# A change to a kernel

A Trainium2 kernel in raw Bass. Each change is traced through the code before it is run; then its result is given, and at the end why.

## The inputs

From the reference program:

~~~python
D_MODEL = 1024
BATCH = 1
SEQ = 512
DEPTH = 1
CHUNK = 64
MIX_WIDTH = D_MODEL
POOL_WIDTH = MIX_WIDTH // 2
POOL_WINDOWS = (2, 4, 8, 16)
POOL_GROUPS = len(POOL_WINDOWS)
POOL_GROUP_DIM = POOL_WIDTH // POOL_GROUPS
ATTN_WIDTH = MIX_WIDTH - POOL_WIDTH
HEAD_DIM = 64
N_Q_HEADS = ATTN_WIDTH // HEAD_DIM
N_KV_HEADS = 2
GQA_GROUP = N_Q_HEADS // N_KV_HEADS
KV_WIDTH = N_KV_HEADS * HEAD_DIM
WINDOW = 128
WINDOW_CHUNKS = max(1, int(round(WINDOW / CHUNK)))
IN_WIDTH = POOL_WIDTH + ATTN_WIDTH + 2 * KV_WIDTH
PEER_HEADS = 8
PEER_NKEYS = 128
PEER_EXPERTS = PEER_NKEYS * PEER_NKEYS
PEER_TOPK = 16
PEER_QDIM = 256
PEER_HALF = PEER_QDIM // 2
PEER_TOKEN_BLOCK = 128
PLE_DIM = 256
LN_EPS = 1e-5
DEEPNORM_ALPHA = (2.0 * DEPTH) ** 0.25
DEEPNORM_BETA = (8.0 * DEPTH) ** -0.25
kernel_name = "hybrid_pool_swa_peer_deepnorm"
_drawn_inputs = setup_inputs
def setup_inputs(seed: int = 0) -> dict:
    key = jax.random.key(seed)
    ks = jax.random.split(key, 24)
    f32 = jnp.float32
    D = D_MODEL
    nrm = lambda k, shape, sc: jax.random.normal(k, shape, f32) * sc
    return {
        "x": nrm(ks[0], (BATCH, SEQ, D), 1.0),
        "p": nrm(ks[1], (DEPTH, BATCH, SEQ, PLE_DIM), 1.0),
        "ln_in_g": 1.0 + nrm(ks[2], (D,), 0.02),
        "ln_in_b": nrm(ks[3], (D,), 0.02),
        "w_in": nrm(ks[4], (DEPTH, D, IN_WIDTH), D ** -0.5),
        "pool_w": nrm(ks[5], (DEPTH, POOL_GROUPS, POOL_GROUP_DIM, POOL_GROUP_DIM), POOL_GROUP_DIM ** -0.5),
        "pool_scale": 1.0 + nrm(ks[6], (DEPTH, POOL_WIDTH), 0.02),
        "attn_sinks": nrm(ks[7], (DEPTH, N_Q_HEADS), 0.5),
        "w_o": nrm(ks[8], (DEPTH, MIX_WIDTH, D), MIX_WIDTH ** -0.5 * DEEPNORM_BETA),
        "ln1_g": 1.0 + nrm(ks[9], (DEPTH, D), 0.02),
        "ln1_b": nrm(ks[10], (DEPTH, D), 0.02),
        "peer_wq": nrm(ks[11], (DEPTH, D, PEER_HEADS * PEER_QDIM), D ** -0.5),
        "peer_subkeys": nrm(ks[12], (DEPTH, PEER_HEADS, 2, PEER_NKEYS, PEER_HALF), PEER_HALF ** -0.5),
        "peer_u": nrm(ks[13], (DEPTH, PEER_EXPERTS, D), D ** -0.5),
        "peer_v": nrm(ks[14], (DEPTH, PEER_EXPERTS, D), DEEPNORM_BETA),
        "ple_w": nrm(ks[15], (DEPTH, PLE_DIM, D), PLE_DIM ** -0.5 * DEEPNORM_BETA),
        "ple_gate_w": nrm(ks[16], (DEPTH, D, D), D ** -0.5),
        "ple_gate_b": nrm(ks[17], (DEPTH, D), 0.01),
        "ln2_g": 1.0 + nrm(ks[18], (DEPTH, D), 0.02),
        "ln2_b": nrm(ks[19], (DEPTH, D), 0.02),
    }
def setup_inputs(seed=0):
    import zlib
    import numpy as np
    out = dict(_drawn_inputs(seed))
    spreads = {}
    factors = {'pool_scale': 2.742,
     'attn_sinks': 18.644,
     'ple_gate_b': 57.938,
     'ln2_g': 8.472,
     'ln2_b': 8.285}
    for name, (base, spread) in spreads.items():
        noise = np.random.default_rng([zlib.crc32(name.encode()), seed]).standard_normal(out[name].shape)
        drawn = base * np.exp(spread * noise) if base else spread * noise
        out[name] = __import__('jax').numpy.asarray(drawn.astype(out[name].dtype))
    for name, factor in factors.items():
        out[name] = (out[name] * factor).astype(out[name].dtype)
    return out
~~~

## The kernel

This version passes the check below. Parts that the changes do not touch are left out, as marked.

~~~python
from contextlib import ExitStack
import numpy as np
import concourse.bass as bass
from concourse import mybir
F32 = mybir.dt.float32
F16 = mybir.dt.float16
U32 = mybir.dt.uint32
ALU = mybir.AluOpType
ACT = mybir.ActivationFunctionType
AX = mybir.AxisListType
P = 128
D = 1024
T = 512
TT = T // P
ND = TT - 1
TD = ND * P
KD = D // P
HALF = 512
CHUNK = 64
# ... lines 20 to 25 left out
HEADS = 8
K = 16
NKEY = 128
N_IN, N_O, N_Q, N_G, N_U = 10, 8, 16, 8, 128
COLUMNS = ("k", "v", "q0", "q1", "u0", "q2", "u1", "q3", "u2", "u3")
# ... lines 31 to 37 left out
RING = 4
SPLIT_AHEAD = 2
LOAD_AHEAD = 6
S_ACT = 16.0
S_W = 256.0
S_V = 16.0
S_G = 64.0
ALPHA = 2.0 ** 0.25
EPS = 1e-5
# ... lines 47 to 50 left out
U_GATES = TD // 8
U_KEPT = 8
POOL_FIRST, POOL_TILES = T_Q + SPLIT_AHEAD, N_Q + N_G + U_TOPK + U_SOFTMAX
U_EARLY = U_TOPK + U_SOFTMAX + U_GATES + U_KEPT
N_BOTH = N_U - U_EARLY
T_BOTH = T_U + U_EARLY
T_LATE = T_BOTH + 2 * N_BOTH
N_LATE = U_EARLY
T_ALL = T_LATE + N_LATE
STORED = (N_LATE - U_KEPT) // 4
EIGHTS = N_BOTH // 8
# ... lines 62 to 65 left out
HK = HEADS * K
ROW_RING = 4
KEPT_DOTS = 8
EIGHT_DOTS = (24, 24, 24)
EIGHT_SUMS = (24, 24)
assert U_GATES + KEPT_DOTS + sum(EIGHT_DOTS) == HK and sum(EIGHT_SUMS) + N_LATE - 8 == HK
assert len(EIGHT_DOTS) + len(EIGHT_SUMS) == EIGHTS and N_LATE % 8 == 0
# ... lines 73 to 79 stand in the diff
    return i % 4 if stage else (0, 1, 2, 3, 5, 6, 7, 0)[i]
def norm_batch(stage, i):
    return 0 if stage == 0 else 1 + TT * (stage - 1) + i
class Tile:
    def __init__(self, c, k=0, it=0):
        self.c, self.k, self.it = c, k, it
        self.n = c + k * it if k else c
        self.slot = c % RING
        self.round = c // RING + (k // RING) * it if k else c // RING
    def plus(self, d):
        return Tile(self.c + d, self.k, self.it)
    @property
    def scale(self):
        is_v = self.c >= T_LATE - 2 or T_BOTH + 3 <= self.c and (self.c - T_BOTH) % 2 == 1
        return S_V if is_v else S_W
class Tally:
    def __init__(self, eng, sem):
        self.eng, self.sem, self.count, self.turns = eng, sem, 0, 0
    def mark(self, instruction):
        instruction.then_inc(self.sem, 1)
        self.count += 1
    def settle(self):
        self.eng.wait_ge(self.sem, self.turns + self.count)
    def link(self, instruction):
        self.mark(instruction)
        self.settle()
def at_least(eng, sem, value):
    if isinstance(value, int) and value <= 0:
        return
    eng.wait_ge(sem, value)
def layer(nc, tiles, u_rows, v_rows, x, ple_in, ple_w, norms, gate_b, small, pool_w, subkeys, alibi, ident, iota_oh, iota_k,
# ... lines 111 to 113 left out
    with ExitStack() as ctx:
        def sb(name, shape, dt=F32):
            return ctx.enter_context(nc.sbuf_tensor(name, shape, dt))
        def sem(name):
            return ctx.enter_context(nc.semaphore(name))
        bank = ctx.enter_context(nc.psum_tensor("bank", [P, 8, HALF], F32))
        raw = sb("raw", [P, RING, D])
        cut = sb("cut", [P, RING, 2, D], F16)
        hn = sb("hn", [P, TT, D])
        hT = sb("hT", [P, 2, KD, T], F16)
        norm_rows = sb("norm_rows", [P, 2, D])
        gate_b_row = sb("gate_b_row", [P, D])
        stats = sb("stats", [P, TT, 12])
        moments = sb("moments", [P, TT, 2])
        word = sb("word", [P, 1])
        variance = sb("variance", [P, TT])
        std = sb("std", [P, TT])
        rstd = sb("rstd", [P, TT])
        newton = sb("newton", [P, TT])
        shift = sb("shift", [P, TT])
# ... lines 134 to 206 left out
        sparse_sum = ple_gate[:, 2 * ND:, :].rearrange("p a n -> p (a n)")
# ... lines 208 to 224 left out
        weight_cut = part([RING, 2, TD], F16)
        ident_in, small_in, consts_in, tables_in, ple_loaded, subkeys_in, norms_in = (sem(n) for n in (
            "ident_in", "small_in", "consts_in", "tables_in", "ple_loaded", "subkeys_in", "norms_in"))
        x_in = [sem(f"x_in{t}") for t in range(TT)]
        tile_in = [sem(f"tile_in{s}") for s in range(RING)]
        hi_cut, lo_cut, tile_used = sem("hi_cut"), sem("lo_cut"), sem("tile_used")
        raw_scaled = sem("raw_scaled")
        columns_out = sem("columns_out")
        stats_done, rstd_done, norm_done = sem("stats_done"), sem("rstd_done"), sem("norm_done")
        shift_done, centred, rows_scaled = sem("shift_done"), sem("centred"), sem("rows_scaled")
        turned, turned_hi, turned_lo = sem("turned"), sem("turned_hi"), sem("turned_lo")
        gained_by_dve, gained_by_act = sem("gained_by_dve"), sem("gained_by_act")
        pads_zero, v_turned, v_band_done = sem("pads_zero"), sem("v_turned"), sem("v_band_done")
        s_done, s_out, max_done, exp_done, probs_done = (sem(n) for n in (
            "s_done", "s_out", "max_done", "exp_done", "probs_done"))
        probs_turned, probs_T_done, pv_done, o_hi, o_lo = (sem(n) for n in (
            "probs_turned", "probs_T_done", "pv_done", "o_hi", "o_lo"))
        pool_d_done, pool_prod, pool_own, scale_done, y_hi, y_lo = (sem(n) for n in (
            "pool_d_done", "pool_prod", "pool_own", "scale_done", "y_hi", "y_lo"))
        mix_done, resid_done = sem("mix_done"), sem("resid_done")
        scores_done, scores_out = sem("scores_done"), sem("scores_out")
        ple_prod, ple_out, gate_prod, gate_lin, gate_biased, gate_sig, gated, ple_added = (sem(n) for n in (
            "ple_prod", "ple_out", "gate_prod", "gate_lin", "gate_biased", "gate_sig", "gated", "ple_added"))
        rows_in = [sem(f"rows_in{s}") for s in range(ROW_RING)]
        ids_done, rows_used, dots_done, dots_gelu = (sem(n) for n in (
            "ids_done", "rows_used", "dots_done", "dots_gelu"))
        picks_done, gate_shift, gate_exp, gates_done = (sem(n) for n in (
            "picks_done", "gate_shift", "gate_exp", "gates_done"))
        rows_turned, rows_idx, rows_hi, rows_done = (sem(n) for n in (
            "rows_turned", "rows_idx", "rows_hi", "rows_done"))
        onehot_done, gates_prod, gates_out = sem("onehot_done"), sem("gates_prod"), sem("gates_out")
        gelu_stored = [sem(f"gelu_stored{s}") for s in range(VG)]
        gates_stored = [sem(f"gates_stored{s}") for s in range(2)]
        gates_loaded = [sem(f"gates_loaded{s}") for s in range(2)]
        gelu_loaded = [sem(f"gelu_loaded{s}") for s in range(2)]
# ... lines 260 to 265 stand in the diff
        def _(sp):
            def load(t):
                at_least(sp, lo_cut, t.plus(1 - RING).n)
                src = tiles[t.n] if isinstance(t.n, int) else tiles[bass.ds(t.n, 1)].rearrange("a p n -> (a p) n")
                sp.dma_start(raw[:, t.slot, :], src).then_inc(tile_in[t.slot], 16)
            def store_gelu(group, slot, expert):
                sp.wait_ge(columns_out, N_IN + N_Q + 1 + expert)
                dst = gelu_dram[group, :, slot, :] if isinstance(group, int) else \
                    gelu_dram[bass.ds(group, 1), :, slot, :].rearrange("a p t -> (a p) t")
                sp.dma_start(dst, gelu_out[:, slot, :]).then_inc(gelu_stored[slot], 16)
            def load_gates(group, first, parity):
                at_least(sp, weight_done, VG * (group - 1))
                sp.dma_start(gates_in[:, parity],
                             gates_dram[:, :, bass.ds(first, VG), :].rearrange("c p e t -> p c e t")
                             ).then_inc(gates_loaded[parity], 16)
            def load_gelu(group, parity):
                src = gelu_dram[group] if isinstance(group, int) else \
                    gelu_dram[bass.ds(group, 1)].rearrange("a p e t -> (a p) e t")
                sp.dma_start(gelu_in[:, parity], src).then_inc(gelu_loaded[parity], 16)
            def load_norms(stage):
                at_least(sp, norm_done, TT * stage)
                sp.dma_start(norm_rows[:], norms[stage].partition_broadcast(P)).then_inc(norms_in, 16)
            for t in range(TT):
                sp.dma_start(hn[:, t, :], x[t * P:(t + 1) * P, :]).then_inc(x_in[t], 16)
            sp.dma_start(ident_sb[:], ident).then_inc(ident_in, 16)
            sp.dma_start(small_sb[:], small).then_inc(small_in, 16)
# ... lines 292 to 294 left out
            sp.dma_start(alibi_sb, alibi).then_inc(consts_in, 16)
            sp.dma_start(pool_w_sb, pool_w).then_inc(consts_in, 16)
            load(Tile(3))
            load_norms(0)
            sp.dma_start(ple_in_sb, ple_in).then_inc(ple_loaded, 16)
            sp.dma_start(ple_w_sb, ple_w).then_inc(ple_loaded, 16)
            sp.dma_start(iota_oh_sb[:], iota_oh).then_inc(tables_in, 16)
            sp.dma_start(iota_k_sb[:], iota_k).then_inc(tables_in, 16)
            sp.dma_start(gate_b_row[:], gate_b.partition_broadcast(P)).then_inc(tables_in, 16)
# ... lines 304 to 307 left out
            sp.wait_ge(resid_done, 8)
            sp.dma_start(subkeys_sb, subkeys).then_inc(subkeys_in, 16)
# ... lines 310 to 345 left out
            for s in range(2):
                sp.wait_ge(gates_stored[s], 16 * (GCH // 2))
# ... lines 348 to 362 left out
            for j in range(VG):
                sp.wait_ge(gelu_stored[j], 16 * STORED)
# ... lines 365 to 372 left out
            def late(e):
                fixed = isinstance(e, int)
                for j in range(8):
                    t = Tile(T_LATE + 8 * e + j) if fixed else Tile(T_LATE + j, 8, e)
                    if not fixed or t.n + LOAD_AHEAD < T_ALL:
                        load(t.plus(LOAD_AHEAD))
                    if j % 4 == 1 and not fixed:
                        s = j // 4
                        load_gates(2 * EIGHTS + 2 * e + s + 2, VG * (2 * e + s + 2), s)
                        load_gelu(2 * e + s + 2, s)
                    elif j % 4 == 1 and 2 * e + j // 4 + 2 < N_LATE // VG:
                        s = j // 4
                        load_gates(2 * EIGHTS + 2 * e + s + 2, VG * (2 * e + s + 2), s)
            with sp.Fori(0, N_LATE // 8 - 2) as e:
# ... lines 387 to 406 stand in the diff
                nc.gpsimd.tensor_tensor(hn[:, t, :], hn[:, t, :], norm_rows[:, 0, :], ALU.mult).then_inc(rows_scaled, 1)
                pool.wait_ge(rows_scaled, t + 1)
                nc.gpsimd.tensor_tensor(hn[:, t, :], hn[:, t, :], norm_rows[:, 1, :], ALU.add).then_inc(norm_done, 1)
            pool.wait_ge(pads_zero, 3)
            pool.wait_ge(consts_in, 16 * 2)
            for g in range(GROUPS):
                pool.wait_ge(columns_out, IN_SBUF[f"u{g}"])
                u = pool_u[:, g, :]
                cur, start, step, bufs = u, 0, 1, [pool_a, pool_b]
                while step < WINDOWS[g]:
                    start += step
                    nxt = bufs[0]
                    bufs.reverse()
                    own.link(nc.gpsimd.tensor_tensor(nxt[:, start:], cur[:, start:],
                                                     cur[:, start - step:PAD + T - step], ALU.add))
                    cur, step = nxt, 2 * step
# ... lines 423 to 431 left out
            with pool.Fori(0, POOL_TILES // 4) as it:
                for j in range(4):
                    t = Tile(POOL_FIRST + j, 4, it)
                    pool.wait_ge(hi_cut, t.n + 1)
                    pool.wait_ge(tile_used, t.n - RING + 1)
                    nc.gpsimd.tensor_tensor(cut[:, t.slot, 1, :], raw[:, t.slot, :], cut[:, t.slot, 0, :],
                                            ALU.subtract).then_inc(lo_cut, 1)
            pool.wait_ge(ids_done, 1)
            pool.wait_ge(ple_added, ND)
            pool.wait_ge(gated, TT)
            for kind, table in ((0, u_rows), (1, v_rows)):
                for i in range(HK):
                    at_least(pool, rows_used, HK * kind + i - ROW_RING + 1)
                    nc.gpsimd.indirect_dma_start(
# ... lines 446 to 452 stand in the diff
                for b in (first, first + 1):
                    at_least(pe, ple_out, b - 1)
                    for k in range(2):
                        mm = nc.tensor.matmul(bank[:, 4 + b % 2, :], ple_in_sb[:, k, (b // 2) * P:(b // 2 + 1) * P],
                                              ple_w_sb[:, k, (b % 2) * HALF:(b % 2 + 1) * HALF],
                                              start=(k == 0), stop=(k == 1))
                    mm.then_inc(ple_prod, 1)
            def turn(stage, mine=range(2 * TT)):
                for i in mine:
                    t, kh = i // 2, i % 2
                    pe.wait_ge(norm_done, TT * stage + t + 1)
# ... lines 464 to 466 left out
                    for k in range(4):
                        last = nc.tensor.transpose(bank[:, turn_bank(stage, i), k * P:(k + 1) * P],
                                                   hn[:, t, (4 * kh + k) * P:(4 * kh + k + 1) * P], ident_sb[:])
                    last.then_inc(turned, 1)
            def turn_columns():
                pe.wait_ge(centred, TT)
                for k in range(KD):
                    if k == KD - 1:
                        pe.wait_ge(gained_by_dve, 1)
                    for t in range(TT):
                        last = nc.tensor.transpose(bank[:, turn_bank(0, k), t * P:(t + 1) * P],
                                                   hn[:, t, k * P:(k + 1) * P], ident_sb[:])
                    last.then_inc(turned, 1)
            def columns(t, index, parity, width=T, first_bank=4, as_turned=False):
                pe.wait_ge(lo_cut, t.n + 1)
                at_least(pe, columns_out, index - 1)
                for k in range(KD):
# ... lines 484 to 489 left out
                    last = nc.tensor.matmul(dst, w[1], hT[:, 0, k, 0:width], start=False, stop=(k == KD - 1))
                last.then_inc(tile_used, 1)
            def tokens(t, lhs, first, last_tile, count=None, token_tiles=TT):
                pe.wait_ge(lo_cut, t.n + 1)
                for tt in range(token_tiles):
                    for step, (a, b) in enumerate(((0, 0), (0, 1), (1, 0))):
                        for h in range(2):
                            mm = nc.tensor.matmul(bank[:, 2 * tt + h, :], lhs(a)[:, tt * P:(tt + 1) * P],
                                                  cut[:, t.slot, b, h * HALF:(h + 1) * HALF],
                                                  start=(first and step == 0), stop=(last_tile and step == 2))
                    if count is not None and tt < token_tiles - 1:
                        mm.then_inc(count, 1)
                mm.then_inc(tile_used, 1)
            def tokens_in_turn(run, lhs, count, token_tiles, ready=None):
                for tt in range(token_tiles):
                    for i, t in enumerate(run):
                        if tt == 0:
                            pe.wait_ge(lo_cut, t.n + 1)
                            if ready is not None:
                                pe.wait_ge(weight_lo, ready + i)
                        for step, (a, b) in enumerate(((0, 0), (0, 1), (1, 0))):
                            for h in range(2):
# ... lines 512 to 518 stand in the diff
            def values():
                pe.wait_ge(columns_out, 2)
                for c in range(NCH):
                    last = nc.tensor.transpose(bank[:, 6 + c // 4, (c % 4) * P:(c % 4 + 1) * P],
                                               vT[:, c * CHUNK:c * CHUNK + P], ident_sb[:])
                last.then_inc(v_turned, 1)
            def attn_scores(m):
                j, kv = m // 2, m % 2
                pe.wait_ge(columns_out, IN_SBUF[f"q{j}"])
                at_least(pe, s_out, m - 1)
                r = slice(kv * HD, (kv + 1) * HD)
                for c in range(NCH):
                    last = nc.tensor.matmul(
# ... lines 532 to 534 left out
                last.then_inc(s_done, 1)
            def turn_probs(m, pooled=0):
# ... lines 537 to 539 left out
                for t in range(TT):
                    last = nc.tensor.transpose(bank[:, 2 + m % 2, t * P:(t + 1) * P], probs[:, m % 2, t, :],
                                               ident_sb[:])
                last.then_inc(probs_turned, 1)
            def attend(m):
# ... lines 545 to 549 left out
                for c in range(NCH):
                    last = nc.tensor.matmul(bank[r, 6 + j % 2, c * CHUNK:(c + 1) * CHUNK], v_band[:, c, r],
                                            probs_T[:, m % 2, c * CHUNK:(c + 1) * CHUNK],
                                            start=True, stop=True, skip_group_check=True)
                last.then_inc(pv_done, 1)
# ... lines 555 to 624 left out
            def key_scores(hp, j, index):
                pe.wait_ge(columns_out, index + 1)
                at_least(pe, scores_out, hp - 1)
                for t in range(TT):
                    last = nc.tensor.matmul(bank[:, 6 + j % 2, t * P:(t + 1) * P],
# ... lines 630 to 656 left out
            for w in range(3):
                for t in range(ND):
                    last = nc.tensor.transpose(bank[:, w, t * P:(t + 1) * P], picked[:, w, t, :], ident_sb[:])
# ... lines 660 to 662 left out
            def gate_products(q, b):
                pe.wait_ge(onehot_done, q + 1)
                for four in range(4):
                    at_least(pe, gates_out, 4 * q + four - 3)
                    for u in range(4):
# ... lines 668 to 671 left out
                        mm = nc.tensor.matmul(dst, onehot[:, b, t, :], onehot_lo[:, b, t, :],
                                              start=False, stop=True, skip_group_check=True)
                    mm.then_inc(gates_prod, 1)
# ... lines 675 to 690 left out
            def both(e):
                for p in range(8):
# ... lines 693 to 700 left out
                    tokens(t, lambda a, p=p: weight_cut[:, p % RING, a, :], isinstance(i, int) and i == 0, False,
                           None, ND)
# ... lines 703 to 705 left out
            both(EIGHTS - 1)
            def late(e):
                fixed = isinstance(e, int)
                for v in range(8 - RING if fixed else 8):
                    t = Tile(T_LATE + 8 * e + v) if fixed else Tile(T_LATE + v, 8, e)
                    pe.wait_ge(weight_lo, N_BOTH + 8 * e + v + 1)
                    tokens(t, lambda a, v=v: weight_cut[:, v % RING, a, :], False, False, None, ND)
# ... lines 713 to 720 stand in the diff
                act.wait_ge(tile_in[t.slot], 16 * (t.round + 1))
                at_least(act, tile_used, t.n - RING + 1)
                nc.scalar.activation(cut[:, t.slot, 0, :], raw[:, t.slot, :], ACT.Copy,
                                     scale=t.scale).then_inc(hi_cut, 1)
            def scale_and_split_hi(t):
                act.wait_ge(tile_in[t.slot], 16 * (t.round + 1))
                nc.scalar.activation(raw[:, t.slot, :], raw[:, t.slot, :], ACT.Copy,
                                     scale=S_W).then_inc(raw_scaled, 1)
                act.wait_ge(raw_scaled, t.n - POOL_FIRST + 1)
                act.wait_ge(tile_used, t.n - RING + 1)
                nc.scalar.activation(cut[:, t.slot, 0, :], raw[:, t.slot, :], ACT.Copy).then_inc(hi_cut, 1)
            def take_ple(first):
                for b in (first, first + 1):
                    act.wait_ge(ple_prod, b + 1)
                    nc.scalar.activation(ple_sb[:, b, :], bank[:, 4 + b % 2, :], ACT.Copy).then_inc(ple_out, 1)
            def turn_hi(stage, mine=range(2 * TT)):
                for i in mine:
                    t, kh = i // 2, i % 2
                    act.wait_ge(turned, KD * stage + i + 1)
                    nc.scalar.activation(hT[:, 0, 4 * kh:4 * kh + 4, t * P:(t + 1) * P],
                                         bank[:, turn_bank(stage, i), :].rearrange("p (k t) -> p k t", k=4), ACT.Copy,
                                         scale=S_ACT).then_inc(turned_hi, 1)
            def take(n, dst):
                act.wait_ge(tile_used, n + 1)
                nc.scalar.activation(dst, bank[:, 4 + n % 2, :], ACT.Copy,
                                     scale=1 / (S_W * S_ACT)).then_inc(columns_out, 1)
            def exponentials(m):
                act.wait_ge(max_done, m + 1)
                for t in range(TT):
                    nc.scalar.activation(probs[:, m % 2, t, :], probs[:, m % 2, t, :], ACT.Exp,
                                         bias=neg_max[:, m % 2, t:t + 1],
                                         accum_out=row_sum[:, m % 2, t:t + 1])
                nc.scalar.activation(sink_exp[:, m % 2, :], neg_max[:, m % 2, :], ACT.Exp,
                                     bias=sink[:, m:m + 1]).then_inc(exp_done, 1)
            def take_probs_T(m):
                act.wait_ge(probs_turned, m + 1)
                at_least(act, pv_done, m - 1)
                nc.scalar.activation(probs_T[:, m % 2, :], bank[:, 2 + m % 2, :], ACT.Copy).then_inc(probs_T_done, 1)
            def take_o(j):
                act.wait_ge(pv_done, 2 * j + 2)
                nc.scalar.activation(mixT[:, 0, j, :], bank[:, 6 + j % 2, :], ACT.Copy,
                                     scale=S_ACT).then_inc(o_hi, 1)
            def roots(stage, i=None):
                order = norm_order(stage)
                mine = range(TT) if i is None else (i,)
                cols = slice(0, TT) if i is None else slice(order[i], order[i] + 1)
                n = norm_batch(stage, i)
                act.wait_ge(stats_done, n + 1)
                nc.scalar.activation(std[:, cols], variance[:, cols], ACT.Sqrt).then_inc(rstd_done, 1)
                act.wait_ge(shift_done, n + 1)
                for m in mine if stage else range(2):
                    t = order[m]
                    nc.scalar.activation(hn[:, t, :], hn[:, t, :], ACT.Identity, bias=shift[:, t:t + 1],
                                         scale=rstd[:, t:t + 1]).then_inc(centred, 1)
            def take_y(g):
                act.wait_ge(pool_prod, g + 1)
                act.wait_ge(scale_done, 1)
                nc.scalar.activation(mixT[:, 0, PAIRS + g, :], bank[:, 2 + g % 2, :], ACT.Copy,
                                     scale=pool_scale_s[:, g:g + 1]).then_inc(y_hi, 1)
            def gain(k):
                act.wait_ge(turned, k + 1)
                nc.scalar.activation(x_turned[:, k, :], bank[:, turn_bank(0, k), :], ACT.Identity,
                                     bias=gain_cols[:, 1, k:k + 1],
                                     scale=gain_cols[:, 0, k:k + 1]).then_inc(gained_by_act, 1)
# ... lines 785 to 898 left out
            def gelu(t, slot, group=None, used=None, kept=None):
# ... lines 900 to 907 left out
                nc.scalar.activation(dst, bank[:, 6 + slot % 2, 0:TD], ACT.Gelu,
                                     scale=1 / (S_W * S_ACT)).then_inc(columns_out, 1)
# ... lines 910 to 932 left out
            def take_gates(q, b, s, chunk_round):
                for four in range(4):
# ... lines 935 to 937 left out
                    first = BATCH * b + 4 * four
# ... lines 939 to 957 left out
            def weight_high(i, slot, last_use):
                act.wait_ge(weight_done, i + 1)
                if last_use is not None:
                    act.wait_ge(tile_used, last_use + 1)
                nc.scalar.activation(weight_cut[:, slot, 0, :], weight[:, slot, :], ACT.Copy).then_inc(weight_hi, 1)
# ... lines 963 to 991 left out
            nc.scalar.activation(dots[:], dots[:], ACT.Gelu).then_inc(dots_gelu, 1)
            for e in range(len(EIGHT_DOTS), EIGHTS):
                both(e)
            def late(e, end=False):
                fixed = isinstance(e, int)
                for v in range(8):
                    t = Tile(T_LATE + 8 * e + v) if fixed else Tile(T_LATE + v, 8, e)
# ... lines 999 to 1011 stand in the diff
            def split_lo(t):
                dve.wait_ge(hi_cut, t.n + 1)
                at_least(dve, tile_used, t.n - RING + 1)
                nc.vector.scalar_tensor_tensor(out=cut[:, t.slot, 1, :], in0=raw[:, t.slot, :], scalar=t.scale,
                                               in1=cut[:, t.slot, 0, :], op0=ALU.mult,
                                               op1=ALU.subtract).then_inc(lo_cut, 1)
            def turn_lo(stage):
                for i in range(2 * TT):
                    t, kh = i // 2, i % 2
                    dve.wait_ge(turned_hi, KD * stage + i + 1)
                    nc.vector.scalar_tensor_tensor(
                        out=hT[:, 1, 4 * kh:4 * kh + 4, t * P:(t + 1) * P],
                        in0=bank[:, turn_bank(stage, i), :].rearrange("p (k t) -> p k t", k=4), scalar=S_ACT,
                        in1=hT[:, 0, 4 * kh:4 * kh + 4, t * P:(t + 1) * P], op0=ALU.mult,
                        op1=ALU.subtract).then_inc(turned_lo, 1)
            def layer_norm(stage, i):
                t = norm_order(stage)[i]
                dve.wait_ge(centred, TT * stage + i + 1)
                dve.wait_ge(norms_in, 16 * (stage + 1))
                nc.vector.tensor_tensor(hn[:, t, :], hn[:, t, :], norm_rows[:, 0, :],
                                        ALU.mult).then_inc(rows_scaled, 1)
# ... lines 1033 to 1041 stand in the diff
            def row_moments(stage, eps, i=None):
                mine = range(TT) if i is None else (norm_order(stage)[i],)
                cols = slice(mine[0], mine[-1] + 1)
                own.settle()
                for t in mine:
                    own.mark(nc.vector.bn_aggr(moments[:, t, :], stats[:, t, :]))
                own.settle()
                nc.vector.tensor_scalar(variance[:, cols], moments[:, cols, 1], eps, None,
                                        ALU.add).then_inc(stats_done, 1)
                dve.wait_ge(rstd_done, norm_batch(stage, i) + 1)
                r, n = rstd[:, cols], newton[:, cols]
                own.link(nc.vector.reciprocal(r, std[:, cols]))
                own.link(nc.vector.tensor_tensor(n, r, r, ALU.mult))
                own.link(nc.vector.tensor_tensor(n, n, variance[:, cols], ALU.mult))
                own.link(nc.vector.tensor_scalar(n, n, -0.5, 1.5, ALU.mult, ALU.add))
                own.link(nc.vector.tensor_tensor(r, r, n, ALU.mult))
                nc.vector.scalar_tensor_tensor(out=shift[:, cols], in0=moments[:, cols, 0], scalar=-1.0, in1=r,
                                               op0=ALU.mult, op1=ALU.mult).then_inc(shift_done, 1)
            def mask_and_max(m):
# ... lines 1061 to 1063 left out
                nc.vector.scalar_tensor_tensor(
                    out=buf, in0=bank[:, m % 2, :].rearrange("p (t k) -> p t k", t=TT), scalar=HD ** -0.5,
                    in1=alibi_sb[:, m:m + 1, :].to_broadcast([P, TT, P]), op0=ALU.mult,
                    op1=ALU.add).then_inc(s_out, 1)
# ... lines 1068 to 1070 left out
                nc.vector.tensor_scalar(neg_max[:, m % 2, :], row_max[:, m % 2, :], sink[:, m:m + 1], -1.0,
                                        ALU.max, ALU.mult).then_inc(max_done, 1)
            def normalise(m):
# ... lines 1074 to 1077 left out
                nc.vector.tensor_tensor(probs[:, m % 2], probs[:, m % 2],
                                        inv_den[:, m % 2, :].unsqueeze(2).to_broadcast([P, TT, P]),
                                        ALU.mult).then_inc(probs_done, 1)
# ... lines 1081 to 1085 left out
            def take_y(g):
                dve.wait_ge(y_hi, g + 1)
                nc.vector.scalar_tensor_tensor(out=mixT[:, 1, PAIRS + g, :], in0=bank[:, 2 + g % 2, :],
                                               scalar=pool_scale_s[:, g:g + 1], in1=mixT[:, 0, PAIRS + g, :],
                                               op0=ALU.mult, op1=ALU.subtract).then_inc(y_lo, 1)
# ... lines 1091 to 1189 left out
                def settle():
                    own.settle()
                    own.mark(nc.vector.memset(word[:], 0.0))
# ... lines 1193 to 1380 left out
            def add_row(j, a, a_round):
                dve.wait_ge(rows_in[j % ROW_RING], 16 * (HK // ROW_RING + a_round + 1))
                dve.wait_ge(rows_used, HK + a)
                nc.vector.scalar_tensor_tensor(out=sparse_sum, in0=expert_rows[:, j % ROW_RING, :],
                                               scalar=sparse_w_now[:, j:j + 1], in1=sparse_sum,
                                               op0=ALU.mult, op1=ALU.add).then_inc(rows_used, 1)
# ... lines 1387 to 1426 left out
            first = U_GATES + KEPT_DOTS
            both_dots(0, first, EIGHT_DOTS[0])
            first += EIGHT_DOTS[0]
            count, rounds = EIGHT_DOTS[1], EIGHT_DOTS[1] // ROW_RING
            before = own.count
            with dve.Fori(1, len(EIGHT_DOTS)) as e:
                own.turns, own.count = (count + 1) * (e - 1), before
                both(e, lambda j: dot(j, first // ROW_RING + rounds * (e - 1) + j // ROW_RING), count)
                keep_dots(first + count * (e - 1), count)
                assert own.count - before == count + 1
            own.turns, own.count = 0, before + (count + 1) * (len(EIGHT_DOTS) - 1)
            nc.vector.memset(word[:], 0.0).then_inc(dots_done, 1)
            dve.wait_ge(dots_gelu, 1)
            own.link(nc.vector.scalar_tensor_tensor(out=sparse_w[:], in0=dots[:], scalar=1 / ALPHA,
                                                    in1=picked[:, 2, ND, :], op0=ALU.mult, op1=ALU.mult))
            first = 0
# ... lines 1443 to 1484 stand in the diff
                late(e)
# ... lines 1486 to 1497 stand in the diff
    heads = [m // 2 + 4 * (m % 2) for m in range(8)]
    slopes = np.array([2.0 ** (-(h + 1)) for h in heads], np.float32)
    alibi = np.tile(-slopes[None, :, None] * dist[:, None, :], (2, 1, 1)).astype(np.float32)
    counts = np.stack([1.0 / np.minimum(np.arange(1, PAD + 1), w) for w in WINDOWS]).astype(np.float32)
    counts = np.broadcast_to(counts.reshape(1, -1), (P, GROUPS * PAD))
    onehot = np.broadcast_to(np.arange(NKEY, dtype=np.float16)[None, :], (P, NKEY))
    keys = np.broadcast_to(np.repeat(np.arange(K, dtype=np.float16), K)[None, :], (P, K * K))
    return alibi, counts, np.eye(P, dtype=np.float32), onehot, keys
def kernel(x, p, ln_in_g, ln_in_b, w_in, pool_w, pool_scale, attn_sinks, w_o, ln1_g, ln1_b, peer_wq,
# ... lines 1507 to 1518 left out
    cols = [named[name] for name in COLUMNS]
# ... lines 1520 to 1558 left out
~~~

## The check

Each version is built for the chip and then run in the instruction-level simulator with its race detector on. The run must end, and the outputs must be finite and agree with the reference within bounds. A version can fail by a data race, a semaphore race, a deadlock, NaN or inf, wrong values, a read of memory that it has not written, or a refusal by the build. The simulator fills memory that was never written with NaN and refuses most reads of bytes that still belong to an earlier tile.

## Change 1, to the kernel above

~~~diff
--- before.py
+++ after.py
@@ -73,7 +73,7 @@
 BATCH = 16
 VG = 4
 FINAL_ORDER = (ND, *range(ND))
-POOL_ADDS = ((), (0, 1, 2), (0, 1, 2))
+POOL_ADDS = ((), (0, 1, 2))
 def norm_order(stage):
     return FINAL_ORDER if stage == 2 else range(TT)
 def turn_bank(stage, i):
@@ -260,6 +260,7 @@
         weight_done, weight_hi, weight_lo = sem("weight_done"), sem("weight_hi"), sem("weight_lo")
         experts_done, final_sum, final_done, stored = (sem(n) for n in (
             "experts_done", "final_sum", "final_done", "stored"))
+        final_scaled, pool_final = sem("final_scaled"), sem("pool_final")
         dve_own = sem("dve_own")
         block = ctx.enter_context(nc.Block())
         @block.sync
@@ -387,20 +388,28 @@
                 late(e)
             late(N_LATE // 8 - 2)
             late(N_LATE // 8 - 1)
-            for i, t in enumerate(FINAL_ORDER):
-                sp.wait_ge(final_done, i + 1)
-                sp.dma_start(out[t * P:(t + 1) * P, :], hn[:, t, :]).then_inc(stored, 16)
-            sp.wait_ge(stored, 16 * TT)
+            def store_rows(t, cols):
+                sp.dma_start(out[t * P:(t + 1) * P, cols], hn[:, t, cols]).then_inc(stored, 16)
+            sp.wait_ge(final_done, 1)
+            store_rows(ND, slice(0, D))
+            sp.wait_ge(pool_final, 1)
+            store_rows(0, slice(0, D))
+            sp.wait_ge(final_done, 2)
+            store_rows(ND - 1, slice(0, HALF))
+            sp.wait_ge(pool_final, 2)
+            store_rows(1, slice(0, D))
+            sp.wait_ge(final_done, 3)
+            store_rows(ND - 1, slice(HALF, D))
+            sp.wait_ge(stored, 16 * (TT + 1))
         @block.gpsimd
         def _(pool):
             own = Tally(pool, pool_own)
             def add_b(stage):
                 for i in POOL_ADDS[stage]:
                     pool.wait_ge(rows_scaled, TT * stage + i + 1)
-                    done, before = (final_done, 0) if stage == 2 else (norm_done, TT * stage)
-                    at_least(pool, done, before + i)
+                    at_least(pool, norm_done, TT * stage + i)
                     rows_t = hn[:, norm_order(stage)[i], :]
-                    nc.gpsimd.tensor_tensor(rows_t, rows_t, norm_rows[:, 1, :], ALU.add).then_inc(done, 1)
+                    nc.gpsimd.tensor_tensor(rows_t, rows_t, norm_rows[:, 1, :], ALU.add).then_inc(norm_done, 1)
             pool.wait_ge(norms_in, 16)
             pool.wait_ge(turned_lo, KD)
             for t in range(TT):
@@ -446,7 +455,12 @@
                         expert_rows[:, i % ROW_RING, :], None, table,
                         bass.IndirectOffsetOnAxis(ap=expert_id[:, i:i + 1], axis=0)
                     ).then_inc(rows_in[i % ROW_RING], 16)
-            add_b(2)
+            pool.wait_ge(norms_in, 16 * 3)
+            pool.wait_ge(final_scaled, 3)
+            nc.gpsimd.tensor_tensor(hn[:, 0, :], hn[:, 0, :], norm_rows[:, 1, :], ALU.add).then_inc(pool_final, 1)
+            pool.wait_ge(centred, TT * 2 + 3)
+            own.link(nc.gpsimd.tensor_tensor(hn[:, 1, :], hn[:, 1, :], norm_rows[:, 0, :], ALU.mult))
+            nc.gpsimd.tensor_tensor(hn[:, 1, :], hn[:, 1, :], norm_rows[:, 1, :], ALU.add).then_inc(pool_final, 1)
         @block.tensor
         def _(pe):
             def ple_products(first):
@@ -512,7 +526,7 @@
                                 mm = nc.tensor.matmul(bank[:, 2 * tt + h, :], lhs(i, a)[:, tt * P:(tt + 1) * P],
                                                       cut[:, t.slot, b, h * HALF:(h + 1) * HALF],
                                                       start=False, stop=(i == len(run) - 1 and step == 2))
-                        if tt == token_tiles - 1:
+                        if count is not experts_done and tt == token_tiles - 1:
                             mm.then_inc(tile_used, 1)
                         elif i == len(run) - 1:
                             mm.then_inc(count, 1)
@@ -713,8 +727,17 @@
             with pe.Fori(0, N_LATE // 8 - 1) as e:
                 late(e)
             late(N_LATE // 8 - 1)
-            tokens_in_turn([Tile(T_ALL - RING + i) for i in range(RING)], lambda i, a: weight_cut[:, i, a, :],
-                           experts_done, ND, N_BOTH + N_LATE - RING + 1)
+            last = [Tile(T_ALL - RING + i) for i in range(RING)]
+            tokens_in_turn(last, lambda i, a: weight_cut[:, i, a, :], experts_done, ND - 1,
+                           N_BOTH + N_LATE - RING + 1)
+            for h in range(2):
+                for i, t in enumerate(last):
+                    for step, (a, b) in enumerate(((0, 0), (0, 1), (1, 0))):
+                        mm = nc.tensor.matmul(bank[:, 2 * (ND - 1) + h, :],
+                                              weight_cut[:, i, a, (ND - 1) * P:ND * P],
+                                              cut[:, t.slot, b, h * HALF:(h + 1) * HALF],
+                                              start=False, stop=(i == RING - 1 and step == 2))
+                mm.then_inc(experts_done, 1)
         @block.scalar
         def _(act):
             def split_hi(t):
@@ -999,13 +1022,32 @@
                     if not fixed or t.n + SPLIT_AHEAD < T_ALL:
                         split_hi(t.plus(SPLIT_AHEAD))
                         weight_high(N_BOTH + 8 * e + v + 2, (v + 2) % RING, T_LATE + 8 * e + v + 2 - RING)
+                    if end and v == 1:
+                        final_root(0)
                     if end and v == 2:
-                        roots(2, 0)
+                        final_centre(0)
+            def final_root(i):
+                t = norm_order(2)[i]
+                act.wait_ge(stats_done, norm_batch(2, i) + 1)
+                nc.scalar.activation(std[:, t:t + 1], variance[:, t:t + 1], ACT.Sqrt).then_inc(rstd_done, 1)
+            def final_centre(i):
+                t = norm_order(2)[i]
+                if i == 2:
+                    act.wait_ge(shift_done, norm_batch(1, 0) + 2)
+                    nc.scalar.activation(hn[:, t, :], hn[:, t, :], ACT.Identity, bias=shift[:, t:t + 1],
+                                         scale=rstd[:, t:t + 1]).then_inc(centred, 1)
+                    return
+                for h in range(2):
+                    half = hn[:, t, h * HALF:(h + 1) * HALF]
+                    done = nc.scalar.activation(half, half, ACT.Identity, bias=moments[:, t, 0:1], scale=-1.0)
+                    if h == 1 or i == TT - 1:
+                        done.then_inc(centred, 1)
             with act.Fori(0, N_LATE // 8 - 1) as e:
                 late(e)
             late(N_LATE // 8 - 1, True)
             for i in range(1, TT):
-                roots(2, i)
+                final_root(i)
+                final_centre(i)
         @block.vector
         def _(dve):
             own = Tally(dve, dve_own)
@@ -1033,9 +1075,8 @@
             def add_b(stage, i):
                 t = norm_order(stage)[i]
                 dve.wait_ge(rows_scaled, TT * stage + i + 1)
-                done, before = (final_done, 0) if stage == 2 else (norm_done, TT * stage)
-                at_least(dve, done, before + i)
-                nc.vector.tensor_tensor(hn[:, t, :], hn[:, t, :], norm_rows[:, 1, :], ALU.add).then_inc(done, 1)
+                at_least(dve, norm_done, TT * stage + i)
+                nc.vector.tensor_tensor(hn[:, t, :], hn[:, t, :], norm_rows[:, 1, :], ALU.add).then_inc(norm_done, 1)
             def row_stats(t):
                 for h in range(2):
                     own.mark(nc.vector.bn_stats(stats[:, t, 6 * h:6 * h + 6], hn[:, t, h * HALF:(h + 1) * HALF]))
@@ -1443,42 +1484,72 @@
             for n, count in enumerate(EIGHT_SUMS):
                 both_sums(len(EIGHT_DOTS) + n, first, count)
                 first += count
-            def final_rows(i):
+            def final_sparse():
+                dve.wait_ge(rows_used, 2 * HK)
+                nc.vector.tensor_tensor(hn[:, ND, :], hn[:, ND, :], sparse_sum, ALU.add).then_inc(final_sum, 2)
+            def final_half(t, h):
+                rows_b = hn[:, t, h * HALF:(h + 1) * HALF]
+                nc.vector.scalar_tensor_tensor(out=rows_b, in0=bank[:, 2 * t + h, :],
+                                               scalar=1 / (S_G * S_V * ALPHA), in1=rows_b, op0=ALU.mult,
+                                               op1=ALU.add).then_inc(final_sum, 1)
+            def final_stats(i, h):
                 t = norm_order(2)[i]
-                if t == ND:
-                    dve.wait_ge(rows_used, 2 * HK)
-                    nc.vector.tensor_tensor(hn[:, t, :], hn[:, t, :], sparse_sum, ALU.add).then_inc(final_sum, 2)
-                else:
-                    if t < ND - 1:
-                        dve.wait_ge(experts_done, t + 1)
-                    else:
-                        dve.wait_ge(tile_used, T_ALL)
-                    for h in range(2):
-                        rows_b = hn[:, t, h * HALF:(h + 1) * HALF]
-                        nc.vector.scalar_tensor_tensor(out=rows_b, in0=bank[:, 2 * t + h, :],
-                                                       scalar=1 / (S_G * S_V * ALPHA), in1=rows_b, op0=ALU.mult,
-                                                       op1=ALU.add).then_inc(final_sum, 1)
-                dve.wait_ge(final_sum, 2 * i + 2)
-                row_stats(t)
-                row_moments(2, EPS / ALPHA ** 2, i)
+                dve.wait_ge(final_sum, 2 * i + h + 1)
+                own.mark(nc.vector.bn_stats(stats[:, t, 6 * h:6 * h + 6], hn[:, t, h * HALF:(h + 1) * HALF]))
+            def final_moments(i):
+                t = norm_order(2)[i]
+                sign = 1.0 if i == 2 else -1.0
+                v, r, n = variance[:, t:t + 1], rstd[:, t:t + 1], newton[:, t:t + 1]
+                own.settle()
+                own.link(nc.vector.bn_aggr(moments[:, t, :], stats[:, t, :]))
+                nc.vector.tensor_scalar(v, moments[:, t, 1:2], EPS / ALPHA ** 2, None, ALU.add).then_inc(stats_done, 1)
+                dve.wait_ge(rstd_done, norm_batch(2, i) + 1)
+                own.link(nc.vector.reciprocal(r, std[:, t:t + 1]))
+                own.link(nc.vector.scalar_tensor_tensor(out=n, in0=r, scalar=r, in1=v, op0=ALU.mult, op1=ALU.mult))
+                own.link(nc.vector.tensor_scalar(n, n, -0.5 * sign, 1.5 * sign, ALU.mult, ALU.add))
+                own.link(nc.vector.scalar_tensor_tensor(out=r, in0=r, scalar=1.0, in1=n, op0=ALU.mult, op1=ALU.mult))
+                if i == 2:
+                    nc.vector.scalar_tensor_tensor(out=shift[:, t:t + 1], in0=moments[:, t, 0:1], scalar=-1.0, in1=r,
+                                                   op0=ALU.mult, op1=ALU.mult).then_inc(shift_done, 1)
+            def final_gain(i, cols, ready):
+                t = norm_order(2)[i]
+                dve.wait_ge(centred, TT * 2 + ready)
+                dve.wait_ge(norms_in, 16 * 3)
+                nc.vector.scalar_tensor_tensor(out=hn[:, t, cols], in0=hn[:, t, cols], scalar=rstd[:, t:t + 1],
+                                               in1=norm_rows[:, 0, cols], op0=ALU.mult,
+                                               op1=ALU.mult).then_inc(final_scaled, 1)
+            def final_bias(i, cols, ready):
+                t = norm_order(2)[i]
+                dve.wait_ge(final_scaled, ready)
+                nc.vector.scalar_tensor_tensor(out=hn[:, t, cols], in0=hn[:, t, cols], scalar=1.0,
+                                               in1=norm_rows[:, 1, cols], op0=ALU.mult,
+                                               op1=ALU.add).then_inc(final_done, 1)
             def late(e):
                 fixed = isinstance(e, int)
                 end = fixed and e == N_LATE // 8 - 1
                 if not end:
                     weights_now(first + 8 * e, 8)
+                halves = (slice(0, HALF), slice(HALF, D))
                 for v in range(8):
+                    if end and v == 0:
+                        final_sparse()
+                    if end and v == 1:
+                        final_stats(0, 0)
+                        final_stats(0, 1)
+                    if end and v == 2:
+                        final_moments(0)
+                    if end and v in (3, 4):
+                        final_gain(0, halves[v - 3], 1)
+                    if end and v == 5:
+                        final_bias(0, slice(0, D), 2)
+                    if not end:
+                        add_row(v, first + 8 * e + v, first // ROW_RING + 2 * e + v // ROW_RING)
                     t = Tile(T_LATE + 8 * e + v) if fixed else Tile(T_LATE + v, 8, e)
                     if not fixed or t.n + SPLIT_AHEAD + 1 < T_ALL:
                         make_late(e, v + 3)
                     if not fixed or t.n + SPLIT_AHEAD < T_ALL:
                         weight_low(N_BOTH + 8 * e + v + 2, (v + 2) % RING)
                         split_lo(t.plus(SPLIT_AHEAD))
-                    if not end:
-                        add_row(v, first + 8 * e + v, first // ROW_RING + 2 * e + v // ROW_RING)
-                    if end and v == 2:
-                        final_rows(0)
-                    if end and v == 4:
-                        layer_norm(2, 0)
             before = own.count
             with dve.Fori(0, N_LATE // 8 - 2) as e:
                 own.turns, own.count = e, before
@@ -1486,12 +1557,28 @@
             own.turns, own.count = 0, before + N_LATE // 8 - 2
             late(N_LATE // 8 - 2)
             late(N_LATE // 8 - 1)
-            for i in range(1, TT):
-                final_rows(i)
-                if i > 1:
-                    layer_norm(2, i - 1)
-            layer_norm(2, TT - 1)
-            add_b(2, TT - 1)
+            dve.wait_ge(experts_done, 1)
+            for h in range(2):
+                final_half(0, h)
+            for h in range(2):
+                final_stats(1, h)
+            final_moments(1)
+            final_gain(1, slice(0, D), 2)
+            dve.wait_ge(experts_done, 2)
+            for h in range(2):
+                final_half(1, h)
+            for h in range(2):
+                final_stats(2, h)
+            final_moments(2)
+            for h in range(2):
+                dve.wait_ge(experts_done, 3 + h)
+                final_half(2, h)
+                final_stats(3, h)
+            final_moments(3)
+            for h in range(2):
+                cols = slice(h * HALF, (h + 1) * HALF)
+                final_gain(3, cols, 4 + h)
+                final_bias(3, cols, 4 + h)
 def _tables():
     q, k = np.arange(CHUNK)[:, None], np.arange(P)[None, :] - CHUNK
     dist = np.abs(q - k).astype(np.float32)
~~~

### Trace

1. The hunks in order.
 - Constants: `POOL_ADDS` loses its stage-2 entry.
 - Semaphores: `final_scaled` and `pool_final` are new.
 - SP: five stores, with waits on `final_done` and `pool_final`.
 - Pool: `add_b(2)` gives way to explicit work on `hn[:, 0]` and `hn[:, 1]`.
 - PE: `tokens_in_turn` no longer increments `tile_used` for `experts_done`; the last token tile runs one half at a time into banks 4 and 5.
 - ACT: `roots(2, i)` becomes `final_root` plus `final_centre`.
 - DVE: `add_b` is narrowed; the final stage is rebuilt from `final_sparse`, `final_half`, `final_stats`, `final_moments`, `final_gain` and `final_bias`; `add_row` moves earlier in each turn.

2. PE counts. With `token_tiles` = ND - 1 = 2, tt 0 and tt 1 each take the `elif` at i = 3, so `experts_done` becomes 1, then 2. The half loop adds 3 and 4. DVE waits 1, 2, 3, 4 before banks 0-1, 2-3, 4 and 5. The Trainium skill's PSUM page says matmuls complete in program order, so each count covers its bank. While DVE reads bank 4, PE writes bank 5, and the same page finds accesses to different banks clean. `lo_cut` and `weight_lo` were waited for at tt 0.

3. Does anyone still need the four lost `tile_used` increments? The count ends at T_ALL - 4. `split_hi` and `split_lo` wait for at most (T_ALL - 1) - RING + 1 = T_ALL - 4. `weight_high` asks `last_use + 1` with the largest tile T_ALL - 1 - RING, giving T_ALL - 4. The old `tile_used` wait for T_ALL is removed. No printed wait starves.

4. `final_sum`. `final_sparse` raises it by 2, and `final_stats(0, h)` waits 1 and 2. Rows 0, 1 and 2 raise it to 3-4, 5-6 and 7-8; `final_stats(i, h)` waits 2i + h + 1, which gives exactly those values. Bank reads and statistics are ordered.

5. `centred` is 8 after stages 0 and 1. ACT adds one for i = 0 (9, second half only), one for i = 1 (10), one for i = 2 (11) and two for i = 3 (12, 13). DVE waits 9, 10, 12 and 13; Pool waits TT * 2 + 3 = 11. `final_scaled`: two gains of row 3 give 2, row 0 gives 3, row 2 gives 4 and 5. Pool waits 3, and `final_bias` waits 2, 4, 5. All agree.

6. Stores. `final_done` goes 1, 2, 3 for row tile 3 and the two halves of row tile 2; `pool_final` goes 1, 2 for row tiles 0 and 1. Five stores of 16 make 80 = 16 * (TT + 1). Pool links its multiply before its add on `hn[:, 1]`, and the operands are SBUF only, so the GpSimd ban on PSUM is kept.

7. Signs. For i other than 2, ACT writes mean - x (`scale=-1.0`, bias mean), and `n` is formed with sign -1, so `rstd` is negated; the product is positive. For i = 2 the sign is +1 and ACT applies rstd and shift directly, as Pool's plain gain needs. For i other than 2 the centre reads only `moments`, whose `bn_aggr` is linked before the `stats_done` increment; that read is covered.

8. Last turn interleaving. ACT reaches `final_root(0)` after its v = 1 work, needing `stats_done` 6. DVE issues that in v = 2 after `weight_low` of v = 1, which needs only ACT's `weight_high` of v = 1, already ahead of the root. DVE then waits for `rstd_done` 6, which the root supplies. ACT's v = 2 `weight_high` needs the weight made in DVE's v = 1. No cycle. Moving `add_row` before `make_late` relies on `weights_now`, whose body is left out; nothing is concluded from it.

9. Does `final_centre(2)` wait for the right `shift_done`? The line is `act.wait_ge(shift_done, norm_batch(1, 0) + 2)`. `norm_batch(1, 0)` = 1 + TT * 0 + 0 = 1, so the wait is for 3. The increments so far: `row_moments` in stage 0 gives 1, and stage 1, one call per row tile as its batch numbers 1 to 4 show, brings it to 5. The old `roots(2, 0)` waited for norm_batch(2, 0) + 1 = 6, which agrees with 5 before the final stage. In the new final stage only i = 2 increments it, to 6. The needed value is 6; the wait for 3 was met back in stage 1.

10. Is another wait covering it? ACT's order at i = 2 is: `final_root(2)` waits `stats_done` 8, runs Sqrt on `std[:, 1:2]` and raises `rstd_done` to 8; `final_centre(2)` passes its wait at once and issues Identity on `hn[:, 1, :]` with `bias=shift[:, 1:2]` and `scale=rstd[:, 1:2]`. DVE meanwhile waits for `rstd_done` 8, and only then writes `rstd[:, 1:2]` by `reciprocal`, two later refinements into `newton`, the final write of `rstd`, and then `shift[:, 1:2]`. `stats_done` 8 precedes all of these writes, so it orders none of them. ACT therefore reads both scalars while DVE rewrites them, with nothing between.

11. Could it be another kind first? The bytes were written in stage 1, so they are neither NaN nor unwritten. All `shift_done` increments come from one queue in order and the threshold 3 is not ambiguous, so it is not a semaphore race. Later counts still arrive, so nothing hangs. Row tile 1 would also get stage-1 statistics, but the detector meets the unordered accesses first.

12. Forecast: the wait on 3 where 6 is needed leaves ACT's reads of `rstd[:, 1:2]` and `shift[:, 1:2]` unordered with DVE's writes on every schedule. A data race should be reported; wrong values would be only its consequence. The other rewritten counts agree.

Verdict before the run: it fails with a data race (chance of passing: 3 in 100).

### Result

The version failed with a data race.

~~~text
RaceCondition: Single-core race (core 0)
WRITE(rstd) without proper synchronization with prior op READ(rstd) which is Activation instruction #869, but this WRITE is only synchronized with Activation instructions through #868.
Prior Instruction I-7853 : ACT Activation wait:S[shift_done]>=3 out=[dt.float32@hn_set+1024:[[4096, 128], [1, 1024]]] in=[dt.float32@hn_set+1024:[[4096, 128], [1, 1024]], dt.float32@shift_set+1:[[4, 128], [1, 1]], dt.float32@rstd_set+1:[[4, 128], [1, 1]], 0] func=ActivationFunctionType.Identity  update:S[centred]++1
Current Instruction I-10903 : DVE Reciprocal wait:S[rstd_done]>=8 out=[dt.float32@rstd_set+1:[[4, 128], [1, 1]]] in=[dt.float32@std_set+1:[[4, 128], [1, 1]]]  update:S[dve_own]++1
~~~

## Trying a fix

Steps 9 and 10 found this. ACT's I-7853 carries `S[shift_done]>=3` from `final_centre(2)`; DVE's I-10903, `reciprocal` after `rstd_done` 8, rewrites the `rstd` column it reads. A repair must count 5 earlier increments plus this one: 6, `norm_batch(2, 0) + 1`.

~~~diff
--- before.py
+++ after.py
@@ -1034,5 +1034,5 @@
                 t = norm_order(2)[i]
                 if i == 2:
-                    act.wait_ge(shift_done, norm_batch(1, 0) + 2)
+                    act.wait_ge(shift_done, norm_batch(2, 0) + 1)
                     nc.scalar.activation(hn[:, t, :], hn[:, t, :], ACT.Identity, bias=shift[:, t:t + 1],
                                          scale=rstd[:, t:t + 1]).then_inc(centred, 1)
~~~

The sixth `shift_done` increment follows the settled last write of `rstd` and comes from the write of `shift`, so ACT's read comes after both. DVE reaches it after `rstd_done` 8, which `final_root(2)` raises before ACT waits, so no cycle arises. A second fault that the race hid remains possible, above all in the reordered last turn and `add_row`, which rest partly on left-out lines; the printed counts agree. Chance of passing: 89 in 100.

The patched version passed the check.

The run confirms that the patched version passes with the wait for 6, and so that the count is reached; it was not run on a chip. The patch cures the fault and keeps the whole change. "A repair must count" is too strong: a separate semaphore on the `shift` write would also do. "5 earlier increments" rests partly on left-out calls, but the clean run bears it out: with fewer the wait for 6 would starve, and with more it could pass before this write and the race would stand.

## Why change 1 failed

The rule behind the message is that one engine's write and another engine's read of the same bytes must be ordered. The message met the read first; the kernel needs it after the write. Before the change, `roots(2, 2)` kept it by waiting for `norm_batch(2, 2) + 1` = 8 on `shift_done`, the increment of that row tile's own `shift` write. A chip can meet the fault too: the Trainium skill's architecture page calls unsynced concurrent access to the same memory a real hazard. An early read would take stage-1 scalars into row tile 1 (not run).

The trace in hindsight. The trace's forecast was right. Steps 9 and 10 decided it: a threshold of 3 against the needed 6, and a `stats_done` count that precedes the writes and so orders none of them. The message names `rstd` only; the same race on `shift` is likely, since that write comes later on DVE.

Step 9's count of 5 after stage 1 rests on calls to `row_moments` that are left out, inferred from the batch numbers. Step 8's "needs only" rests on the body of `weight_low`, which is left out too, and DVE's `split_lo` of the same turn also waits for `hi_cut` and `tile_used`. The patched version settles that the wait for 6 is reached, and that the counts closed in steps 2 to 6 hold in the simulator.

To carry over. When a change makes only some row tiles increment a shared semaphore, recount each remaining wait from the increments that are left, and check that its value can be reached only after the particular write it is meant to guard, unless another wait already orders that write and its reader.
